# A change to a kernel

A Trainium2 kernel in raw Bass. Each change is traced through the code before it is run; then its result is given, and at the end why.

## The inputs

From the reference program:

~~~python
D_MODEL = 1024
BATCH = 1
SEQ = 512
DEPTH = 2
DEC_BATCH = 8
DEC_SEQ = 4
PAST_LEN = 4096
PAGE_SIZE = 128
N_A_LAYERS = DEPTH // 2
N_B_LAYERS = DEPTH - N_A_LAYERS
CONV_WIDTH = 31
D_FF = 4 * D_MODEL
N_HEADS = 8
QK_NOPE_DIM = 128
QK_ROPE_DIM = 64
V_HEAD_DIM = 128
Q_LORA = 768
KV_LORA = 256
ROPE_BASE = 10000.0
Q_BLOCK = 128
RMS_EPS = 1e-6
LN_EPS = 1e-5
ATTN_SCALE = (QK_NOPE_DIM + QK_ROPE_DIM) ** -0.5
kernel_name = 'yoco_conformer_conv_mla_decoder_step'
_drawn_inputs = setup_inputs
def setup_inputs(seed: int = 0) -> dict:
    key = jax.random.key(seed)
    ks = iter(jax.random.split(key, 40))
    f32 = jnp.float32
    n_pages = PAST_LEN // PAGE_SIZE
    n_used = DEC_BATCH * n_pages
    n_phys = (n_used * 5) // 4
    def nrm(shape, scale):
        return jax.random.normal(next(ks), shape, f32) * scale
    def gain(shape):
        return 1.0 + nrm(shape, 0.05)
    na, nbl = N_A_LAYERS, N_B_LAYERS
    d = D_MODEL
    page_table = jax.random.permutation(next(ks), n_phys)[:n_used].reshape(DEC_BATCH, n_pages).astype(jnp.int32)
    return {
        'x_prompt': nrm((BATCH, SEQ, d), 1.0),
        'x_sample': nrm((DEC_BATCH, DEC_SEQ, d), 1.0),
        'state_conv': nrm((na, DEC_BATCH, CONV_WIDTH - 1, d), 0.5),
        'cache_ckv': nrm((n_phys, PAGE_SIZE, KV_LORA), 1.0),
        'cache_kpe': nrm((n_phys, PAGE_SIZE, QK_ROPE_DIM), 1.0),
        'page_table': page_table,
        'g_mix': gain((DEPTH, d)),
        'g_ffn': gain((DEPTH, d)),
        'w_up': nrm((DEPTH, d, D_FF), d ** -0.5),
        'w_down': nrm((DEPTH, D_FF, d), 0.5 * D_FF ** -0.5),
        'w_pw1': nrm((na, d, 2 * d), d ** -0.5),
        'b_pw1': nrm((na, 2 * d), 0.02),
        'w_dw': nrm((na, CONV_WIDTH, d), CONV_WIDTH ** -0.5),
        'b_dw': nrm((na, d), 0.02),
        'g_cln': gain((na, d)),
        'b_cln': nrm((na, d), 0.02),
        'w_pw2': nrm((na, d, d), d ** -0.5),
        'b_pw2': nrm((na, d), 0.02),
        'g_kv_in': gain((d,)),
        'w_dkv': nrm((d, KV_LORA), d ** -0.5),
        'g_ckv': gain((KV_LORA,)),
        'w_kr': nrm((d, QK_ROPE_DIM), d ** -0.5),
        'w_uk': nrm((KV_LORA, N_HEADS, QK_NOPE_DIM), KV_LORA ** -0.5),
        'w_uv': nrm((KV_LORA, N_HEADS, V_HEAD_DIM), KV_LORA ** -0.5),
        'w_dq': nrm((nbl, d, Q_LORA), d ** -0.5),
        'g_q': gain((nbl, Q_LORA)),
        'w_uq': nrm((nbl, Q_LORA, N_HEADS * QK_NOPE_DIM), Q_LORA ** -0.5),
        'w_qr': nrm((nbl, Q_LORA, N_HEADS * QK_ROPE_DIM), Q_LORA ** -0.5),
        'w_o': nrm((nbl, N_HEADS * V_HEAD_DIM, d), (N_HEADS * V_HEAD_DIM) ** -0.5),
        'g_final': gain((d,)),
    }
def setup_inputs(seed=0):
    import zlib
    import numpy as np
    out = dict(_drawn_inputs(seed))
    spreads = {}
    factors = {'cache_ckv': 2.77,
     'cache_kpe': 5.254,
     'b_pw1': 2.716,
     'b_cln': 4.382,
     'b_pw2': 2.711,
     'g_q': 8.0}
    for name, (base, spread) in spreads.items():
        noise = np.random.default_rng([zlib.crc32(name.encode()), seed]).standard_normal(out[name].shape)
        drawn = base * np.exp(spread * noise) if base else spread * noise
        out[name] = __import__('jax').numpy.asarray(drawn.astype(out[name].dtype))
    for name, factor in factors.items():
        out[name] = (out[name] * factor).astype(out[name].dtype)
    return out
~~~

## The kernel

This version passes the check below. Parts that the changes do not touch are left out, as marked.

~~~python
from contextlib import ExitStack
import concourse.bass as bass
import numpy as np
from concourse import mybir
F32 = mybir.dt.float32
F32R = mybir.dt.float32r
I32 = mybir.dt.int32
ALU = mybir.AluOpType
ACT = mybir.ActivationFunctionType
AX = mybir.AxisListType
P = 128
D = 1024
DC = D // P
NP = 512
NB, NT = 8, 4
NS = NB * NT
T = NP + NS
HALF = T // 2
KH = DC // 2
# ... lines 20 to 22 left out
FB = FF // D
PAIRS = (FB - 1) * DC // 2
TAPS = 31
HIST = TAPS - 1
SB = 32
GROUPS = P // SB
PE_TAPS = 28
# ... lines 30 to 36 stand in the diff
QC, KC = QL // P, KL // P
PAST, PAGE = 4096, 128
PAGES = PAST // PAGE
RPC = 8
CK = P * RPC
CPS = PAST // CK
# ... lines 43 to 45 left out
SETS = 4
SK = CK // 2
NSC = NCH // 2
SPB = CPS // 2
# ... lines 50 to 55 left out
VEC, at = {}, 0
# ... lines 57 to 62 left out
CON, at = {}, 0
# ... lines 64 to 68 left out
    def __init__(self, eng, sem, lag=0, n=0):
        self.eng, self.sem, self.n = eng, sem, n - lag
# ... lines 71 to 78 left out
    units, blocks = [], []
    def block(name, n, k, cols, dmas=1):
# ... lines 81 to 127 left out
        x.after = None if held[x.place] is None else max(held[x.place:x.place + wide])
# ... lines 129 to 140 left out
def decoder_program(nc, xT, hist, vecs, cons, rope_tab, rows0, page_table, cache_ckv, cache_kpe, w_pw1, w_pw2, w_up, w_down,
                    w_dkv, w_kr, w_dq, w_uq, w_qr, w_uk, w_ukT, w_uv, w_o,
                    o_y, o_convp, o_convs, o_ckv, o_kpe):
    units, blocks = plan()
# ... lines 145 to 157 left out
    with ExitStack() as ctx:
        def sb(name, shape, dt=F32, to=ctx):
            return to.enter_context(nc.sbuf_tensor(name, shape, dt))
        def sem(name):
            return ctx.enter_context(nc.semaphore(name))
# ... lines 163 to 165 left out
        wh, wl = sb("wh", [P, 2, D], F32R), sb("wl", [P, 2, D], F32R)
        t0, t1 = sb("t0", [P, T]), sb("t1", [P, T])
        sq = sb("sq", [P, 2, T])
        acc = sb("acc", [P, T])
        rstd = sb("rstd", [P, T])
        vec, con = sb("vec", [P, NVEC]), sb("con", [P, NCON])
        qs = sb("qs", [P, KC + 2, NB, NS])
        eps = sb("eps", [P, 3])
# ... lines 174 to 178 left out
        ps = ctx.enter_context(nc.psum_tensor("ps", [P, 8, 512], F32))
        first_half = ExitStack()
        xh = sb("xh", [P, DC, T], F32R, first_half)
# ... lines 182 to 184 left out
        xl = sb("xl", [P, DC, T], F32R, first_half)
# ... lines 186 to 199 left out
        mean, acc2 = sb("mean", [P, T], F32, conv_mem), sb("acc2", [P, T], F32, conv_mem)
        invd = sb("invd", [P, P], F32, conv_mem)
        sm, var, rs = sb("sm", [P, 5, 2], F32, conv_mem), sb("var", [P, 5], F32, conv_mem), sb("rs", [P, 5], F32, conv_mem)
# ... lines 203 to 245 left out
        yo = sb("yo", [P, DC, T], F32, last_mem)
        last_mem.close()
        s_vec, s_con, s_hist, s_idx, s_att = (sem(n) for n in ("s_vec", "s_con", "s_hist", "s_idx", "s_att"))
        s_x = [sem(f"s_x{i}") for i in range(4)]
        w_in = [sem("w_in0"), sem("w_in1")]
        w_hi, w_lo = sem("w_hi"), sem("w_lo")
        mm, freed = sem("mm"), sem("freed")
        src, hi, lo = sem("src"), sem("hi"), sem("lo")
        t_in, t_sum, t_hi, t_lo = sem("t_in"), sem("t_sum"), sem("t_hi"), sem("t_lo")
        w_sum_dve, w_sum_pool = sem("w_sum_dve"), sem("w_sum_pool")
        u_copy, u_first, u_read = sem("u_copy"), sem("u_first"), sem("u_read")
        sq_src, sq_out, sq_used = sem("sq_src"), sem("sq_out"), sem("sq_used")
        sum_mm, root, recip = sem("sum_mm"), sem("root"), sem("recip")
        setup = sem("setup")
        dve_at, act_at, pool_at = sem("dve_at"), sem("act_at"), sem("pool_at")
        gate_in, gate = sem("gate_in"), sem("gate")
        u_out = sem("u_out")
        diag_out, conv_mm, conv_used = sem("diag_out"), sem("conv_mm"), sem("conv_used")
        part_act, part_dve, fold_mm = sem("part_act"), sem("part_dve"), sem("fold_mm")
        half_sum, half_mm, mean_out = sem("half_sum"), sem("half_mm"), sem("mean_out")
        stat_in, mean_mm, small_mm, var_out, rs_out, rs_mm = (
            sem(n) for n in ("stat_in", "mean_mm", "small_mm", "var_out", "rs_out", "rs_mm"))
        y_in = sem("y_in")
# ... lines 269 to 280 left out
        ko_mm, ko_out = sem("ko_mm"), sem("ko_out")
        n_mm, n_max, n_exp, n_pt, n_out = (sem(n) for n in ("n_mm", "n_max", "n_exp", "n_pt", "n_out"))
        zeros = sem("zeros")
        e_in, e_diff, e_exp, e_wn, e_fold, e_mm, e_out = (
# ... lines 285 to 290 stand in the diff
        ident4 = con[:, CON["ident4"]:CON["ident4"] + SB]
        ident32 = ident4[0:NS, :]
        def V(name, c=0):
            return vec[:, VEC[name] + c:VEC[name] + c + 1]
# ... lines 295 to 298 left out
            return nat[:, m - 2, :] if 2 <= m < CB - 1 else (nat0, nat1, nat6)[min(m, 2)][:, :]
        def rotaries(j):
            m = j % CB
            return kp[:, m - 2, :] if 2 <= m < CB - 1 else (kp0, kp1, kp6)[min(m, 2)][:, :]
# ... lines 303 to 311 stand in the diff
            return ps[:, (near, near + 1, 6, 2 - near, 4, 5, 7)[i], 0:HALF]
        act_of = ((mh, ml), (mh2, ml2))
        wsum = wuv[:, :, :, :].rearrange("p c h m -> p (c h m)").rearrange("p (s k m) -> p s k m", s=4, k=KH)
        S1, S2, S3, S4 = range(4)
        T1, T2, T3, T4N = range(4)
        def f32(ap):
            return ap.bitcast(F32)
        RING = (0, 1, 2, 7)
        SUMS = ps[:, 6:8, 0:HALF]
        def conv_bank(c):
            return 4 if c < DC - 1 else 0
        blocks5 = [slice(j * P, (j + 1) * P) for j in range(4)] + [slice(T - P, T)]
        RSTD = ps[:, 4:6, :].rearrange("p a b -> p (a b)")[:, 0:T]
# ... lines 325 to 328 left out
        TOFF = [0, 4 * P, 7 * P, 9 * P]
        TW = [4 * P, 3 * P, 2 * P, P]
# ... lines 331 to 334 left out
        def weight(w, u):
            un = units[u]
            at = un.place * KH * P
            return w[:, :, :].rearrange("p a b -> p (a b)")[:, at:at + un.nk * un.m].rearrange("p (c m) -> p c m", c=un.nk)
        def weight_raw(u):
            un = units[u]
            if un.kind == "uk":
                return wuk[:, :, un.n, :]
            if un.kind == "uv":
                return wuv[:, :, 2 * un.n:2 * un.n + 2, :].rearrange("p c h m -> p c (h m)")
            if un.kind == "sum":
                return wsum[:, un.c, :, :]
            b = blocks[un.block]
            place = raw[:, un.block % 2, 0:b["k"] * b["cols"]].rearrange("p (c m) -> p c m", c=b["k"])
            return place[:, un.k0:un.k0 + un.nk, un.col:un.col + P]
# ... lines 350 to 353 left out
        NORMS = [DC, DC, DC, DC, KC, QC, DC, DC]
# ... lines 355 to 360 left out
        def _(sp):
# ... lines 362 to 388 left out
            sp.dma_start(vec[:, :], vecs).then_inc(s_vec, 16)
            load(0)
            for i in range(4):
                sp.dma_start(x[:, 2 * i:2 * i + 2, :], xT[:, 2 * i:2 * i + 2, :]).then_inc(s_x[i], 16)
            sp.dma_start(con[:, :], cons).then_inc(s_con, 16)
# ... lines 394 to 396 left out
            sp.dma_start(pt[:, :], page_table).then_inc(s_idx, 16)
            sp.dma_start(r0[:, :], rows0).then_inc(s_idx, 16)
            for n in range(2, MB[0] + FB * DC - 2):
                if n == units[U_PW2].block + 2:
                    sp.wait_ge(state_out, 2)
                    sp.dma_start(o_convp, sc[:, :, :]).then_inc(s_out, 16)
                    sp.dma_start(o_convs, ss_[:, :, :, :]).then_inc(s_out, 16)
                load(n)
            sp.wait_ge(s_out, 32)
            sp.wait_ge(mm, LD[0] - 4)
            sp.dma_start(rope[:, :, :], rope_tab).then_inc(s_att, 16)
            sp.dma_start(wuk[:, :, :, :], w_uk.rearrange("(c p) h d -> p c h d", p=P)).then_inc(s_att, 16)
            load(MB[0] + FB * DC - 2)
            sp.dma_start(wuv[:, :, :, :], w_uv.rearrange("(c p) h v -> p c h v", p=P)).then_inc(s_att, 16)
            sp.dma_start(wukT[:, :, :], w_ukT).then_inc(s_att, 16)
            load(MB[0] + FB * DC - 1)
            for n in range(MB[0] + FB * DC, units[U_WO].block):
                if blocks[n]["name"] == "qr" and blocks[n]["n"] == 0:
                    sp.wait_ge(src, FB * DC + 3)
                    sp.dma_start(o_ckv, kv[:, 0:KC, :]).then_inc(s_out, 16)
                    sp.dma_start(o_kpe, kv[0:ROPE, KC, :]).then_inc(s_out, 16)
                load(n)
            for n in range(units[U_WO].block, len(blocks)):
                load(n)
            for c in range(DC - YP):
                if c < YP:
                    sp.wait_ge(y_out2, c + 1)
                    sp.dma_start(o_y[:, DC - YP + c, :], yo[:, DC - YP + c, :]).then_inc(s_out, 16)
                sp.wait_ge(y_out, c + 1)
                sp.dma_start(o_y[:, c, :], yo[:, c, :]).then_inc(s_out, 16)
            sp.wait_ge(s_out, 64 + 16 * DC)
        @block.gpsimd
        def _(pool):
            pf = nc.gpsimd
            def low(u):
                pool.wait_ge(w_hi, u + 1)
                pf.tensor_tensor(weight(wl, u), weight_raw(u), f32(weight(wh, u)), ALU.subtract).then_inc(w_lo, 1)
            def third_sum(layer, q):
                n = MB[layer] + DC // 2 + 2 * q
                pool.wait_ge(w_in[n % 2], blocks[n]["landed"])
                if q > 0:
                    pool.wait_ge(w_lo, LU[layer] + (q - 1) * PAIR + FACTORS)
                a11, a12, a21, a22 = pair_raw(layer, q)
                pf.tensor_tensor(wsum[:, S3, :, :], a11, a21, ALU.subtract).then_inc(w_sum_pool, 1)
            def fourth_sum(layer, q):
                pool.wait_ge(w_sum_dve, 2 * (layer * PAIRS + q) + 2)
                a11, a12, a21, a22 = pair_raw(layer, q)
                pf.tensor_tensor(wsum[:, S4, :, :], a12, wsum[:, S2, :, :], ALU.subtract).then_inc(w_sum_pool, 1)
            def mlp(layer):
# ... lines 446 to 448 left out
                for q in range(PAIRS):
                    u = LU[layer] + q * PAIR
                    low(u)
                    low(u + 1)
                    fourth_sum(layer, q)
                    for j in range(2, PAIR):
                        low(u + j)
                    if q + 1 < PAIRS:
                        third_sum(layer, q + 1)
                for j in range(DC):
                    low(LD[layer] + j)
            def diagonals(c):
                pool.wait_ge(s_con, 16)
                if c >= 2:
                    pool.wait_ge(conv_mm, c - 1)
                w = vec[:, VEC["w_dw"] + c * TAPS:VEC["w_dw"] + c * TAPS + PE_TAPS]
# ... lines 465 to 471 stand in the diff
            pool.wait_ge(diag_out, 1)
            pool.wait_ge(w_lo, 4)
            pf.memset(qs[64:128, KC, :, :], 0.0).then_inc(zeros, 1)
            pool.wait_ge(zeros, 1)
            pf.memset(qs[0:64, KC + 1, :, :], 0.0).then_inc(zeros, 1)
            pool.wait_ge(zeros, 2)
            pool.wait_ge(s_idx, 32)
            for k in range(CPS):
                pf.tensor_scalar(rows[:, :, k], pt[:, :], float(PAGE // RPC), None, ALU.mult).then_inc(pool_at, 1)
            pool.wait_ge(pool_at, CPS)
            for b in range(NB):
                pf.tensor_tensor(rows[:, b, :], rows[:, b, :], r0[:, :], ALU.add).then_inc(pool_at, 1)
# ... lines 484 to 494 left out
            def gather(j):
                if j >= CB:
                    pool.wait_ge(ko_mm, 1 + (j - CB) // 2 + 1)
                at = rows[:, j // CPS, j % CPS:j % CPS + 1]
# ... lines 499 to 512 left out
            pf.memset(fold_new[:, :, :], 0.0).then_inc(zeros, 1)
            pool.wait_ge(zeros, 3)
            pf.memset(e_g[:, SETS, :, 0], -BIG).then_inc(zeros, 1)
            pool.wait_ge(zeros, 4)
            pf.memset(e_g[:, SETS, :, 1], 0.0).then_inc(zeros, 1)
            pool.wait_ge(zeros, 5)
            low(U_WO)
            low(U_WO + 1)
            pool.wait_ge(pv_mm, NH)
            for j in range(4, NCH):
                gather(j)
            for u in range(U_WO + 2, ML[1]):
# ... lines 525 to 530 stand in the diff
        def _(act):
            af = nc.scalar
            src_, lo_sq, root_in = Seq(act, src), Seq(act, sq_used, 2), Seq(act, sum_mm)
            sq_in, gate_ = Seq(act, sq_src), Seq(act, gate_in)
            own = Seq(act, act_at)
            def load_roots():
                af.activation(eps[:, 2:3], eps[:, 0:1], ACT.Sqrt).then_inc(act_at, 1)
                own()
            def high(u):
                un = units[u]
                if un.kind == "sum":
# ... lines 542 to 551 left out
                af.activation(weight(wh, u), weight_raw(u), ACT.Copy).then_inc(w_hi, 1)
# ... lines 553 to 555 left out
            def split_hi(dst, a, scale=1.0):
                af.activation(dst, a, ACT.Copy, scale=scale).then_inc(hi, 1)
            nsq = [0]
            def square(a):
                lo_sq()
                af.activation(sq[:, nsq[0] % 2, :], a, ACT.Square).then_inc(sq_out, 1)
                nsq[0] += 1
            def root_of(dim, e=0, to=None):
                root_in()
                af.activation(halves(to or rstd[:, :]), SUMS, ACT.Sqrt, bias=eps[:, e:e + 1],
                              scale=1.0 / dim).then_inc(root, 1)
            def rotate(u):
                for k in range(4):
                    to, of = slice(32 * k, 32 * k + 32), slice(32 * (k ^ 1), 32 * (k ^ 1) + 32)
                    a = t0[of, :] if u == U_KR else ps[of, 2 * (u % 2):2 * (u % 2) + 2, 0:HALF]
                    af.activation(t1[to, :] if u == U_KR else halves(t1[to, :]), a, ACT.Copy).then_inc(rot, 1)
            def squares_after(c):
                for k in STAT_AFTER.get(c, ()):
                    sq_in()
                    square(v[:, k, :])
            def partial(c):
                act.wait_ge(conv_mm, c + 1)
                if c > 0:
                    act.wait_ge(fold_mm, c)
                for i in range(2):
                    af.activation(vst[:, i, :], ps[:, conv_bank(c) + i, :], ACT.Copy).then_inc(part_act, 1)
# ... lines 582 to 594 left out
            act.wait_ge(s_con, 16)
            for c in range(DC):
# ... lines 597 to 600 left out
                af.activation(t1[:, :], t1[:, :], ACT.Sigmoid, bias=V("b_pw1", DC + c)).then_inc(gate, 1)
                if c == DC - 1:
                    act.wait_ge(u_out, 2 * DC)
                    af.activation(ss_[:, :, :, :].rearrange("p c b t -> p (c b) t"),
                                  exs[:, :, :, NT:NT + HIST].rearrange("p c b t -> p (c b) t"), ACT.Copy).then_inc(state_out, 1)
                    af.activation(sc[:, :, :], ext[:, :, NP:NP + HIST], ACT.Copy).then_inc(state_out, 1)
                if c > 0:
# ... lines 608 to 615 stand in the diff
            af.activation(rs[:, :], var[:, :], ACT.Sqrt, bias=eps[:, 1:2], scale=1.0).then_inc(root, 1)
            y_ = Seq(act, y_in)
            for c in range(DC):
                y_()
                t = (t0, t1)[c % 2][:, :]
                af.activation(t, t, ACT.Silu, bias=V("b_cln", c), scale=V("g_cln", c)).then_inc(act_at, 1)
                own()
                split_hi(mh[:, c, :], t)
            def new_x(u, dst, g):
                ahead(u)
                c = units[u].n
                act.wait_ge(freed, units[u].done)
# ... lines 628 to 631 left out
            def scaled_x(layer, g, k):
# ... lines 633 to 635 left out
                for e in range(2):
                    c = k + e * KH
                    af.activation(bb[:, k % 2, e, :], x[:, c, :], ACT.Copy, scale=V(g, c)).then_inc(t_in, 1)
            def token_high(layer, k):
                act.wait_ge(t_sum, 4 * (layer * KH + k) + 4)
                af.activation(th[:, k, :, :], tt[:, k % 2, :, :], ACT.Copy).then_inc(t_hi, 1)
            def squared(f, j):
# ... lines 643 to 645 left out
                af.activation(act_of[f % 2][0][:, j, :], t, ACT.Square).then_inc(hi, 1)
# ... lines 647 to 703 left out
            for part in (slice(0, 64), slice(64, P)):
                at = slice(0, 2) if part.start == 0 else slice(2, 4)
# ... lines 706 to 772 left out
            for h in range(NH):
# ... lines 774 to 794 left out
                af.activation(mh[:, h, 0:NP], ps[:, 7, :], ACT.Copy).then_inc(pv_hi, 1)
                if h + 1 < NH and (h + 1) % 2 == 0:
                    rotary_samples((h + 1) // 2)
            def weights_out(b):
                act.wait_ge(e_diff, b + 1)
                af.activation(e_w[:, :, :], e_d[:, :, :], ACT.Exp, scale=SCALE).then_inc(e_exp, 1)
            def folded_out(b):
                act.wait_ge(e_mm, b + 1)
                af.activation(os_[:, :, :, NT * b:NT * b + NT].rearrange("p c h t -> p (c h) t"),
                              FOLDED.rearrange("p (a t) -> p a t", t=NT), ACT.Copy).then_inc(e_out, 1)
            def probs_out(i):
                act.wait_ge(kp_mm, i + 1)
                af.activation(pts[:, :, :].rearrange("p a b -> p (a b)"), ps[:, 5, :], ACT.Copy).then_inc(kp_out, 1)
# ... lines 808 to 813 left out
            af.activation(pn[:, :, :].rearrange("p a b -> p (a b)"), ps[0:NS, 5, 0:2 * P], ACT.Copy).then_inc(n_out, 1)
# ... lines 815 to 827 left out
            af.activation(mh[:, :, NP:T], ps[:, 5, 0:NH * NS].rearrange("p (h s) -> p h s", s=NS), ACT.Copy).then_inc(s_hi, 1)
            for c in range(DC):
                new_x(U_WO + c, xh2, "g_ffn1")
            mlp(1, "g_ffn1")
            for c in range(DC):
                u = LD[1] + c
                ahead(u)
# ... lines 835 to 841 stand in the diff
            hi_, sq_, root_, own = Seq(dve, hi), Seq(dve, sq_out), Seq(dve, root), Seq(dve, dve_at)
            nsq = [0]
            def link(ins):
                ins.then_inc(dve_at, 1)
                own()
            nlo = [0]
            def low(dst, a, high, scale=None):
                nlo[0] += 1
                hi_()
                if scale is None:
                    df.tensor_tensor(dst, a, f32(high), ALU.subtract).then_inc(lo, 1)
                else:
                    df.scalar_tensor_tensor(dst, a, scale, f32(high), ALU.mult, ALU.subtract).then_inc(lo, 1)
            def low_done():
                dve.wait_ge(lo, nlo[0])
            def add_square(begin):
                sq_()
                a = sq[:, nsq[0] % 2, :]
                if begin:
                    df.tensor_copy(acc[:, :], a).then_inc(sq_used, 1)
                else:
                    df.tensor_tensor(acc[:, :], acc[:, :], a, ALU.add).then_inc(sq_used, 1)
                nsq[0] += 1
                dve.wait_ge(sq_used, nsq[0])
            def reciprocal(to=None):
                root_()
                r = to or rstd[:, :]
                link(df.reciprocal(r, r))
            def scaled(u, dst):
                dve.wait_ge(mm, u + 1)
                df.tensor_tensor(halves(dst), acc_of(u), halves(rstd[:, :]), ALU.mult).then_inc(freed, 1)
                dve.wait_ge(freed, units[u].done)
            df.memset(eps[:, 0:1], RMS_EPS).then_inc(setup, 1)
            df.memset(eps[:, 1:2], LN_EPS).then_inc(setup, 1)
            link(df.memset(ext[:, :, 0:HIST], 0.0))
            link(df.memset(invd[:, :], 1.0 / D))
# ... lines 878 to 883 stand in the diff
            dve.wait_ge(s_hist, 16)
            dve.wait_ge(s_con, 16)
            def gates(c):
                dve.wait_ge(mm, 2 * c + 2)
                df.tensor_tensor(halves(t1[:, :]), acc_of(2 * c + 1), halves(rstd[:, :]), ALU.mult).then_inc(gate_in, 1)
                dve.wait_ge(gate_in, c + 1)
                dve.sem_inc(freed, 1)
            def gated(c):
                dve.wait_ge(gate, c + 1)
                df.scalar_tensor_tensor(ext[:, c, HIST:], t0[:, 0:NP], V("b_pw1", c), t1[:, 0:NP], ALU.add, ALU.mult).then_inc(u_out, 1)
                df.scalar_tensor_tensor(exs[:, c, :, HIST:], t0[:, NP:T].rearrange("p (b t) -> p b t", t=NT), V("b_pw1", c),
                                        t1[:, NP:T].rearrange("p (b t) -> p b t", t=NT), ALU.add, ALU.mult).then_inc(u_out, 1)
                dve.wait_ge(u_out, 2 * c + 2)
            def sample_taps(c):
                w = vec[:, VEC["w_dw"] + c * TAPS:VEC["w_dw"] + (c + 1) * TAPS].unsqueeze(1).to_broadcast([P, NB, TAPS])
                for t in range(NT):
                    df.tensor_tensor(tap[:, :, t, :], exs[:, c, :, t:t + TAPS], w, ALU.mult).then_inc(dve_at, 1)
# ... lines 901 to 904 left out
            def dve_taps(c):
                dst = v[:, c, 0:NP]
                for k in range(PE_TAPS, TAPS):
                    w, a = V("w_dw", c * TAPS + k), ext[:, c, k:k + NP]
                    if k == PE_TAPS:
                        link(df.tensor_scalar(dst, a, w, V("b_dw", c), ALU.mult, ALU.add))
                    else:
                        link(df.scalar_tensor_tensor(dst, a, w, dst, ALU.mult, ALU.add))
            def partial(c):
                dve.wait_ge(conv_mm, c + 1)
                if c > 0:
                    dve.wait_ge(fold_mm, c)
                for i in range(2, GROUPS):
                    df.tensor_copy(vst[:, i, :], ps[:, conv_bank(c) + i, :]).then_inc(part_dve, 1)
            def finish(c):
# ... lines 920 to 925 stand in the diff
                else:
                    link(df.tensor_tensor(total, total, a, ALU.add))
            def square_to(total, begin):
                sq_()
                a = sq[:, nsq[0] % 2, :]
                if begin:
                    df.tensor_copy(total, a).then_inc(sq_used, 1)
                else:
                    df.tensor_tensor(total, total, a, ALU.add).then_inc(sq_used, 1)
                nsq[0] += 1
                dve.wait_ge(sq_used, nsq[0])
            def statistics(c):
                if c < EARLY:
                    add_to(acc[:, :], v[:, c, :], c == 0)
                    if c == EARLY - 1:
                        dve.sem_inc(half_sum, 1)
                    return
                for k in STAT_AFTER[c]:
                    df.tensor_tensor(v[:, k, :], v[:, k, :], mean[:, :], ALU.subtract).then_inc(sq_src, 1)
                    nsub[0] += 1
                    dve.wait_ge(sq_src, nsub[0])
                    add_to(acc[:, :], v[:, k, :], k == 0)
                    square_to(acc2[:, :], k == 0)
            nsub = [0]
# ... lines 950 to 953 left out
            for c in range(DC):
                if c + 1 < DC:
                    scaled(2 * c + 2, t0[:, :])
                if c == EARLY + 1:
                    dve.wait_ge(half_mm, 1)
                    df.tensor_scalar(halves(mean[:, :]), SUMS, 1.0 / (EARLY * P), None, ALU.mult).then_inc(mean_out, 1)
                    dve.wait_ge(mean_out, 1)
                if 0 < c < DC - 1:
                    finish(c - 1)
                if c + 1 < DC:
                    gates(c + 1)
# ... lines 965 to 998 stand in the diff
                    normed_v(c + 1)
                low(ml[:, c, :], (t0, t1)[c % 2][:, :], mh[:, c, :])
            def new_x(u, dst, high, g, bias=None):
                c = units[u].n
                dve.wait_ge(mm, u + 1)
                if bias is None:
                    df.tensor_tensor(halves(x[:, c, :]), acc_of(u), halves(x[:, c, :]), ALU.add).then_inc(freed, 1)
                else:
                    df.scalar_tensor_tensor(halves(x[:, c, :]), acc_of(u), V(bias, c), halves(x[:, c, :]), ALU.add, ALU.add).then_inc(freed, 1)
                dve.wait_ge(freed, units[u].done)
                low(dst[:, c, :], x[:, c, :], high[:, c, :], V(g, c))
                add_square(c == 0)
            dve.wait_ge(s_out, 32)
            for c in range(DC):
                new_x(U_PW2 + c, xl, xh, "g_ffn0", "b_pw2")
            def relu(dst, a, scale, sem_=None):
                ins = df.scalar_tensor_tensor(dst, a, 0.0, scale, ALU.max, ALU.mult)
# ... lines 1016 to 1019 left out
            def down(u, c):
                dve.wait_ge(mm, u + 1)
                df.tensor_tensor(halves(x[:, c, :]), acc_of(u), halves(x[:, c, :]), ALU.add).then_inc(freed, 1)
            def token_sums(layer, k):
# ... lines 1024 to 1028 left out
                df.tensor_tensor(tt[:, i, T1, :], near[:, TB], near[:, TA], ALU.subtract).then_inc(t_sum, 1)
                df.tensor_tensor(tt[:, i, T3, :], far[:, TB], near[:, TB], ALU.subtract).then_inc(t_sum, 1)
                dve.wait_ge(t_sum, 4 * n + 1)
                df.tensor_tensor(tt[:, i, T2, :], far[:, TB], tt[:, i, T1, :], ALU.subtract).then_inc(t_sum, 1)
                dve.wait_ge(t_sum, 4 * n + 3)
                df.tensor_tensor(tt[:, i, T4N, :], far[:, TA], tt[:, i, T2, :], ALU.subtract).then_inc(t_sum, 1)
            def token_low(layer, k):
                dve.wait_ge(t_hi, layer * KH + k + 1)
                df.tensor_tensor(tl[:, k, :, :], tt[:, k % 2, :, :], f32(th[:, k, :, :]), ALU.subtract).then_inc(t_lo, 1)
# ... lines 1038 to 1226 left out
            def collect(b):
# ... lines 1228 to 1230 left out
                at, g = SPB * (b % 2), NS * (b % SETS)
# ... lines 1232 to 1243 left out
            def weights(b):
# ... lines 1245 to 1253 left out
                df.tensor_scalar(wn[:, :, :], e_w[:, :, :], e_m[:, 2:3], None, ALU.mult).then_inc(e_wn, 1)
# ... lines 1255 to 1262 left out
            df.tensor_scalar(nmxn[:, :], stn[:, :, 0], -SCALE, None, ALU.mult).then_inc(n_max, 2)
            keys(0, (3, 5, 7, 9))
            for i in range(NSC):
# ... lines 1266 to 1268 left out
                df.tensor_scalar(nmx[:, i % SETS:i % SETS + 1], m, -SCALE, None, ALU.mult).then_inc(ks_max, 1)
# ... lines 1270 to 1283 left out
            df.tensor_tensor(ml[:, :, NP:T], ps[:, 5, 0:NH * NS].rearrange("p (h s) -> p h s", s=NS), f32(mh[:, :, NP:T]), ALU.subtract).then_inc(s_lo, 1)
            for c in range(DC):
                new_x(U_WO + c, xl2, xh2, "g_ffn1")
            mlp(1, FB * DC + 3 + NH // 2)
            for c in range(DC):
# ... lines 1289 to 1300 stand in the diff
            lo_, root_ = Seq(pe, lo), Seq(pe, root, 1)
# ... lines 1302 to 1310 stand in the diff
                cols = cols or [(h, slice(h * HALF, (h + 1) * HALF), HALF) for h in range(2)]
# ... lines 1312 to 1320 stand in the diff
                nsum[0] += 1
                pe.wait_ge(sq_used, sum(NORMS[:nsum[0]]))
                root_()
                for h in range(2):
                    m = tf.matmul(ps[:, 6 + h, 0:HALF], ones, acc[:, h * HALF:(h + 1) * HALF], start=True, stop=True)
                m.then_inc(sum_mm, 1)
            def query_sums():
                nsum[0] += 1
                pe.wait_ge(sq_used, sum(NORMS[:nsum[0]]))
                root_()
                for i in range(4):
                    tf.matmul(ps[:, 6, i:i + 1], acc[:, i * P:(i + 1) * P], ones[:, 0:1], start=True, stop=True)
                tf.matmul(ps[:, 6, 4:4 + NS], ones, acc[:, NP:T], start=True, stop=True).then_inc(sum_mm, 1)
            def run(u0, n, ah, al, fresh=True):
                for j in range(n):
                    product(u0 + j, ah, al, fresh and j == 0)
                    if j == 0:
                        sums()
            def tap_products(c):
                pe.wait_ge(diag_out, c + 1)
                pe.wait_ge(u_out, 2 * (c + 1))
                if 0 < c < DC - 1:
                    pe.wait_ge(conv_used, c)
# ... lines 1344 to 1350 stand in the diff
                            part = slice(SB * i, SB * (i + 1))
                            m = tf.matmul(ps[SB * j:SB * (j + 1), conv_bank(c) + i, :], diag[part, c % 2, s + j, :], ext[part, c, s + j:s + j + NP],
                                          start=(s == 0), stop=(s == PE_TAPS - GROUPS))
                m.then_inc(conv_mm, 1)
            def fold_products(c):
                pe.wait_ge(part_act, 2 * (c + 1))
                pe.wait_ge(part_dve, 2 * (c + 1))
                for i in range(GROUPS):
                    m = tf.matmul(ps[SB * i:SB * (i + 1), conv_bank(c), :], ident4, vst[:, i, :], start=True, stop=True)
                m.then_inc(fold_mm, 1)
            def total(matrix, a):
                for h in range(2):
                    m = tf.matmul(ps[:, 6 + h, 0:HALF], matrix, a[:, h * HALF:(h + 1) * HALF], start=True, stop=True)
                return m
            def product_pair(u, ah, al):
                def chunk(w_, k):
                    for n, (w, a) in enumerate(((wh, ah), (wh, al), (wl, ah))):
                        for h in range(2):
                            m = tf.matmul(ps[:, 2 * (w_ % 2) + h, 0:HALF], weight(w, w_)[:, k, :], a[:, k, h * HALF:(h + 1) * HALF],
                                          start=(k == 0 and n == 0), stop=(k == DC - 1 and n == 2))
                    return m
                begin(u)
                begin(u + 1)
# ... lines 1374 to 1378 left out
                    if k >= LAG:
                        chunk(u + 1, k - LAG)
                for k in range(DC - LAG, DC):
# ... lines 1382 to 1393 stand in the diff
                    total(ones, acc).then_inc(half_mm, 1)
                if 0 < c < DC - 1:
                    fold_products(c - 1)
                if c + 1 < DC:
# ... lines 1398 to 1413 stand in the diff
            for j in range(5):
                at = slice(0, P) if j < 4 else slice(P - NS, P)
                m = tf.matmul(RSTD[:, j * P:j * P + (P if j < 4 else NS)], rs[:, j:j + 1].to_broadcast([P, P]), ident[:, at],
                              start=True, stop=True)
            m.then_inc(rs_mm, 1)
            product_pair(U_PW2, mh, ml)
            for c in range(2, DC):
                product(U_PW2 + c, mh, ml)
            def factor(u, i, ah, al, part):
                pe.wait_ge(w_lo, u + i + 1)
                hw, lw = weight(wh, u + i), weight(wl, u + i)
                for k in range(KH):
                    for n, (w, a) in enumerate(((hw, ah), (hw, al), (lw, ah))):
                        m = tf.matmul(factor_out(u, i), w[:, k, :], part(a, k), start=(k == 0 and n == 0), stop=(k == KH - 1 and n == 2))
                m.then_inc(mm, 1)
            def down_half(u, ah, al):
                k0 = units[u].k0
                pe.wait_ge(w_lo, u + 1)
                if k0 == 0:
                    pe.wait_ge(freed, units[u].out - 1)
# ... lines 1434 to 1513 left out
            def turned(h):
                pe.wait_ge(pr_out, 4 * h + 4)
                for j in range(4):
                    for i in range(j, 4):
                        at = (3 * P if j == 3 else 0) + (i - j) * P
                        at = at - P if j == 3 else at
# ... lines 1520 to 1523 left out
            def outputs(h):
                pe.wait_ge(freed, units[UV[h // 2][1]].done)
                for j in range(4):
                    if j < 3:
                        pe.wait_ge(pt_lo, 3 * h + j + 1)
                    at = slice(TOFF[j], TOFF[j] + TW[j])
# ... lines 1530 to 1612 left out
            def folded(b):
# ... lines 1614 to 1616 left out
                for c in range(KC):
                    cols = slice(c * P, (c + 1) * P)
# ... lines 1619 to 1680 left out
            for h in range(NH):
                for k in range(KC):
                    m = tf.matmul(ps[:, 5, h * NS:(h + 1) * NS], wuv[:, k, h, :], os_[:, k, h, :], start=(k == 0), stop=(k == KC - 1))
            m.then_inc(s_mm, 1)
            out_first(U_WO + 1, range(DC))
            pe.wait_ge(s_lo, 1)
            for c in range(2):
                out_second(U_WO + c)
# ... lines 1689 to 1695 stand in the diff
    import concourse.bacc as bacc
    from concourse.bass_utils import run_bass_kernel_spmd as run_kernel
    n = np.asarray
    features = lambda a: n(a).reshape(-1, P).T
    tokens = np.concatenate([n(x_prompt)[0], n(x_sample).reshape(NS, D)], 0)
# ... lines 1701 to 1738 left out
~~~

## The check

Each version is built for the chip and then run in the instruction-level simulator with its race detector on. The run must end, and the outputs must be finite and agree with the reference within bounds. A version can fail by a data race, a semaphore race, a deadlock, NaN or inf, wrong values, a read of memory that it has not written, or a refusal by the build. The simulator fills memory that was never written with NaN and refuses most reads of bytes that still belong to an earlier tile.

## Change 1, to the kernel above

~~~diff
--- before.py
+++ after.py
@@ -30,7 +30,7 @@
 EARLY = 2
 STAT_AFTER = {2: (0, 2), 3: (1, 3), 4: (4,), 5: (5,), 6: (6,), 7: (7,)}
 LAG = 3
-YP = 3
+YP = 2
 NH = 8
 ROPE = 64
 QL, KL = 768, 256
@@ -285,6 +285,7 @@
             sem(n) for n in ("e_in", "e_diff", "e_exp", "e_wn", "e_fold", "e_mm", "e_out"))
         s_mm, s_hi, s_lo = sem("s_mm"), sem("s_hi"), sem("s_lo")
         y_out, y_out2, s_out = sem("y_out"), sem("y_out2"), sem("s_out")
+        f_mm, f_sum, f_root, f_recip = (sem(n) for n in ("f_mm", "f_sum", "f_root", "f_recip"))
         ident = con[:, CON["ident"]:CON["ident"] + P]
         ones = con[:, CON["ones"]:CON["ones"] + P]
         cos, sin = rope[:, 0, :], rope[:, 1, :]
@@ -303,9 +304,10 @@
         mask_new = con[:, CON["maskn"]:CON["maskn"] + 2 * NS].rearrange("p (a b) -> p a b", a=2)
         def halves(ap):
             return ap.rearrange("p (a b) -> p a b", a=2)
+        def bank_of(u):
+            return 4 if u == 2 else 2 * (units[u].out % 2)
         def acc_of(u):
-            b = 2 * (units[u].out % 2)
-            return ps[:, b:b + 2, 0:HALF]
+            return ps[:, bank_of(u):bank_of(u) + 2, 0:HALF]
         TA, TB = slice(0, HALF), slice(HALF, T)
         def factor_out(u, i):
             near = 2 * (units[u].out % 2)
@@ -465,7 +467,7 @@
                 pf.tensor_tensor(diag[:, c % 2, :, :], ident4.unsqueeze(1).to_broadcast([P, PE_TAPS, SB]),
                                  w.unsqueeze(2).to_broadcast([P, PE_TAPS, SB]), ALU.mult).then_inc(diag_out, 1)
             low(0)
-            low(1)
+            pool.wait_ge(w_lo, 2)
             low(2)
             low(3)
             diagonals(0)
@@ -525,6 +527,7 @@
                 low(u)
             mlp(1)
             pool.wait_ge(recip, 1)
+            pool.wait_ge(y_in, 2 * DC)
             for c in range(DC - YP, DC):
                 pf.tensor_tensor(yo[:, c, :], yo[:, c, :], rstd[:, :], ALU.mult).then_inc(y_out2, 1)
         @block.scalar
@@ -608,8 +611,8 @@
                     partial(c - 1)
                 squares_after(c - 2)
             load_roots()
+            squares_after(DC - 2)
             partial(DC - 1)
-            squares_after(DC - 2)
             squares_after(DC - 1)
             root_in()
             act.wait_ge(var_out, 1)
@@ -835,7 +838,10 @@
                 act.wait_ge(freed, units[u].done)
                 square(x[:, c, :])
                 af.activation(yo[:, c, :], x[:, c, :], ACT.Copy, scale=V("g_final", c)).then_inc(y_in, 1)
-            root_of(D)
+            act.wait_ge(f_sum, 1)
+            af.activation(t0[:, 16:21], t0[:, 0:5], ACT.Sqrt, bias=eps[:, 0:1], scale=1.0 / D).then_inc(f_root, 1)
+            act.wait_ge(f_mm, 3)
+            af.activation(rstd[:, :], RSTD, ACT.Copy).then_inc(recip, 1)
         @block.vector
         def _(dve):
             df = nc.vector
@@ -878,6 +884,9 @@
             dve.wait_ge(s_vec, 16)
             for c in range(DC):
                 low(xl[:, c, :], x[:, c, :], xh[:, c, :], V("g_mix0", c))
+            dve.wait_ge(w_lo, 1)
+            dve.wait_ge(w_hi, 2)
+            df.tensor_tensor(weight(wl, 1), weight_raw(1), f32(weight(wh, 1)), ALU.subtract).then_inc(w_lo, 1)
             for c in range(DC):
                 add_square(c == 0)
             reciprocal()
@@ -920,6 +929,8 @@
                 dve.wait_ge(fold_mm, c + 1)
                 df.tensor_tensor(v[:, c, 0:NP], v[:, c, 0:NP], ps[:, conv_bank(c), :], ALU.add).then_inc(conv_used, 1)
                 dve.wait_ge(conv_used, c + 1)
+            def shifted(c):
+                link(df.tensor_tensor(v[:, c, :], v[:, c, :], mean[:, :], ALU.subtract))
             def add_to(total, a, begin):
                 if begin:
                     link(df.tensor_copy(total, a))
@@ -965,34 +976,47 @@
                     gated(c + 1)
                     sample_taps(c + 1)
                 dve_taps(c)
-                partial(c)
-                if c == DC - 1:
-                    finish(c - 1)
-                if c > 0:
-                    statistics(c - 1)
-            finish(DC - 1)
-            statistics(DC - 1)
+                if c < DC - 1:
+                    partial(c)
+                    if c > 0:
+                        statistics(c - 1)
+            k = DC - 2
+            finish(k)
+            df.tensor_tensor(v[:, k, :], v[:, k, :], mean[:, :], ALU.subtract).then_inc(sq_src, 1)
+            nsub[0] += 1
+            dve.wait_ge(sq_src, nsub[0])
+            shifted(DC - 1)
+            add_to(acc[:, :], v[:, k, :], False)
+            partial(DC - 1)
+            square_to(acc2[:, :], False)
             dve.sem_inc(stat_in, 1)
+            dve.wait_ge(fold_mm, DC)
+            df.tensor_tensor(v[:, DC - 1, 0:NP], v[:, DC - 1, 0:NP], ps[:, conv_bank(DC - 1), :], ALU.add).then_inc(sq_src, 1)
+            dve.wait_ge(small_mm, 1)
+            link(df.tensor_copy(sm[:, :, :], ps[:, 5, 0:10].rearrange("p (a b) -> p a b", b=2)))
             def centred(c):
                 df.tensor_tensor(halves(v[:, c, :]), halves(v[:, c, :]), SUMS, ALU.subtract).then_inc(sq_src, 1)
             dve.wait_ge(mean_mm, 1)
-            for c in range(3):
+            for c in range(2):
                 centred(c)
-            dve.wait_ge(small_mm, 1)
-            link(df.tensor_scalar(sm[:, :, :], ps[:, 4, 0:10].rearrange("p (a b) -> p a b", b=2), 1.0 / D, None, ALU.mult))
+            dve.wait_ge(small_mm, 2)
+            dve.sem_inc(sq_used, 1)
+            nsq[0] += 1
+            link(df.tensor_tensor(sm[:, :, :], ps[:, 4, 0:10].rearrange("p (a b) -> p a b", b=2), sm[:, :, :], ALU.add))
             link(df.tensor_tensor(var[:, :], sm[:, :, 0], sm[:, :, 0], ALU.mult))
             df.tensor_tensor(var[:, :], sm[:, :, 1], var[:, :], ALU.subtract).then_inc(var_out, 1)
-            for c in range(3, 5):
-                centred(c)
+            centred(2)
             root_()
             df.reciprocal(rs[:, :], rs[:, :]).then_inc(rs_out, 1)
-            for c in range(5, DC):
+            for c in range(3, DC - 1):
                 centred(c)
-            dve.wait_ge(rs_mm, 1)
-            dve.wait_ge(sq_src, 2 * DC)
             def normed_v(c):
                 df.tensor_tensor((t0, t1)[c % 2][:, :], v[:, c, :], RSTD, ALU.mult).then_inc(y_in, 1)
+            dve.wait_ge(rs_mm, 1)
+            dve.wait_ge(sq_src, 2 * DC - 1)
             normed_v(0)
+            centred(DC - 1)
+            dve.wait_ge(sq_src, 2 * DC)
             for c in range(DC):
                 if c + 1 < DC:
                     low_done()
@@ -1289,12 +1313,18 @@
                 u = LD[1] + c
                 dve.wait_ge(mm, u + 1)
                 df.tensor_tensor(halves(x[:, c, :]), acc_of(u), halves(x[:, c, :]), ALU.add).then_inc(freed, 1)
-                add_square(c == 0)
+                if c < DC - 1:
+                    add_square(c == 0)
+            dve.wait_ge(f_mm, 1)
+            link(df.tensor_copy(t0[:, 0:5], ps[:, 7, 0:5]))
+            dve.wait_ge(f_mm, 2)
+            df.tensor_tensor(t0[:, 0:5], ps[:, 6, 0:5], t0[:, 0:5], ALU.add).then_inc(f_sum, 1)
+            dve.wait_ge(f_root, 1)
+            df.reciprocal(t0[:, 16:21], t0[:, 16:21]).then_inc(f_recip, 1)
             dve.wait_ge(y_in, 2 * DC)
-            reciprocal()
-            dve.sem_inc(recip, 1)
+            dve.wait_ge(f_mm, 3)
             for c in range(DC - YP):
-                df.tensor_tensor(yo[:, c, :], yo[:, c, :], rstd[:, :], ALU.mult).then_inc(y_out, 1)
+                df.tensor_tensor(yo[:, c, :], yo[:, c, :], RSTD, ALU.mult).then_inc(y_out, 1)
         @block.tensor
         def _(pe):
             tf = nc.tensor
@@ -1302,9 +1332,9 @@
             nsum = [0]
             def begin(u):
                 pe.wait_ge(w_lo, u + 1)
-                if units[u].out >= 2:
+                if units[u].out > 2:
                     pe.wait_ge(freed, units[u].out - 1)
-            def product(u, ah, al, fresh=False, cols=None):
+            def product(u, ah, al, fresh=False, cols=None, norm_at=None):
                 begin(u)
                 hw, lw = weight(wh, u), weight(wl, u)
                 nk = units[u].nk
@@ -1312,9 +1342,12 @@
                 for k in range(nk):
                     if fresh:
                         lo_()
+                    if k == norm_at:
+                        pe.wait_ge(s_con, 16)
+                        sums()
                     for n, (w, a) in enumerate(((hw, ah), (hw, al), (lw, ah))):
                         for bank, part, width in cols:
-                            m = tf.matmul(ps[:, 2 * (u % 2) + bank, 0:width], w[:, k, :], a[:, k, part],
+                            m = tf.matmul(ps[:, bank_of(u) + bank, 0:width], w[:, k, :], a[:, k, part],
                                           start=(k == 0 and n == 0), stop=(k == nk - 1 and n == 2))
                 m.then_inc(mm, 1)
             def sums():
@@ -1344,7 +1377,7 @@
                 if c == DC - 1:
                     pe.wait_ge(freed, 2 * DC)
                 for s in range(0, PE_TAPS, GROUPS):
-                    if c == DC - 1 and s == 2 * GROUPS:
+                    if c == DC - 1 and s == 4 * GROUPS:
                         fold_products(c - 1)
                     for i in range(GROUPS):
                         for j in range(GROUPS):
@@ -1382,12 +1415,10 @@
                     m = chunk(u + 1, k)
                 m.then_inc(mm, 1)
             product(0, xh, xl, True)
-            pe.wait_ge(s_con, 16)
-            sums()
             product(1, xh, xl)
             for c in range(DC):
                 if c + 1 < DC:
-                    product(2 * c + 2, xh, xl)
+                    product(2 * c + 2, xh, xl, norm_at=2 if c == 0 else None)
                 if c == EARLY + 1:
                     pe.wait_ge(half_sum, 1)
                     pe.wait_ge(part_dve, 2 * c)
@@ -1398,16 +1429,28 @@
                     product(2 * c + 3, xh, xl)
                 if c == 0:
                     root_()
+                    pe.wait_ge(freed, 3)
                 if c == EARLY + 1:
                     pe.wait_ge(mean_out, 1)
                 tap_products(c)
             fold_products(DC - 1)
+            def mean_part(a, begin, end):
+                for h in range(2):
+                    m = tf.matmul(ps[:, 6 + h, 0:HALF], invd[:, :], a[:, h * HALF:(h + 1) * HALF], start=begin, stop=end)
+                return m
+            def small_part(bank, at, a):
+                for j, b in enumerate(blocks5):
+                    m = tf.matmul(ps[:, bank, at + 2 * j:at + 2 * j + 1], a[:, b], invd[:, 0:1], start=True, stop=True)
+                return m
             pe.wait_ge(stat_in, 1)
-            total(invd[:, :], acc).then_inc(mean_mm, 1)
-            for j, b in enumerate(blocks5):
-                for e, a in enumerate((acc, acc2)):
-                    m = tf.matmul(ps[:, 4, 2 * j + e:2 * j + e + 1], a[:, b], ones[:, 0:1], start=True, stop=True)
-            m.then_inc(small_mm, 1)
+            mean_part(acc, True, False)
+            small_part(5, 0, acc)
+            small_part(5, 1, acc2).then_inc(small_mm, 1)
+            pe.wait_ge(sq_src, DC)
+            mean_part(v[:, DC - 1, :], False, True).then_inc(mean_mm, 1)
+            small_part(4, 0, v[:, DC - 1, :])
+            pe.wait_ge(sq_out, 2 * DC)
+            small_part(4, 1, sq[:, (2 * DC - 1) % 2, :]).then_inc(small_mm, 1)
             nsum[0] += 1
             pe.sem_inc(sum_mm, 1)
             pe.wait_ge(rs_out, 1)
@@ -1689,7 +1732,20 @@
             for c in range(2, DC):
                 product(U_WO + c, mh, ml)
             mlp(1, xh2, xl2)
-            sums()
+            def last_sums(bank, a):
+                for j, b in enumerate(blocks5):
+                    m = tf.matmul(ps[:, bank, j:j + 1], a[:, b], ones[:, 0:1], start=True, stop=True)
+                m.then_inc(f_mm, 1)
+            pe.wait_ge(sq_used, sum(NORMS) - 1)
+            last_sums(7, acc)
+            pe.wait_ge(sq_out, sum(NORMS))
+            last_sums(6, sq[:, (sum(NORMS) - 1) % 2, :])
+            pe.wait_ge(f_recip, 1)
+            for j in range(5):
+                at = slice(0, P) if j < 4 else slice(P - NS, P)
+                m = tf.matmul(RSTD[:, j * P:j * P + (P if j < 4 else NS)], t0[:, 16 + j:17 + j].to_broadcast([P, P]), ident[:, at],
+                              start=True, stop=True)
+            m.then_inc(f_mm, 1)
 def kernel(x_prompt, x_sample, state_conv, cache_ckv, cache_kpe, page_table, g_mix, g_ffn, w_up, w_down,
            w_pw1, b_pw1, w_dw, b_dw, g_cln, b_cln, w_pw2, b_pw2, g_kv_in, w_dkv, g_ckv, w_kr, w_uk, w_uv,
            w_dq, g_q, w_uq, w_qr, w_o, g_final):
~~~

### Trace

1. Hunks in order.
 - `YP = 2`: the last two chunks of yo go to Pool.
 - Semaphores f_mm, f_sum, f_root, f_recip are added.
 - `bank_of(u)`: unit 2 accumulates in banks 4-5, others in 2*(out%2).
 - Pool: `low(1)` becomes a wait for w_lo 2, and a wait on y_in is added. DVE does unit 1's subtraction.
 - ACT: `squares_after(DC - 2)` moves before `partial(DC - 1)`. The tail uses t0[:,16:21], and rstd is copied from RSTD.
 - DVE: `shifted`, a new end of the convolution (sm, acc, acc2, v, banks 0, 4, 5, sq_src, sq_used), and a new tail (t0, banks 4-7).
 - PE: `out > 2`, `norm_at`, the fold at s == 4*GROUPS, a wait for freed 3, `mean_part`, `small_part`, `last_sums`, and products of reciprocal columns with ident into RSTD.

2. Can w_lo be met out of order now that two engines increment it? Pool's low(0) brings 1. DVE waits for w_lo 1 and w_hi 2, then brings 2. Pool waits for 2 before low(2). PE's wait for 1 can only be met by unit 0 and its wait for 2 only by unit 1. The chain is total. The raw weights DVE reads had landed before ACT's high(1), which w_hi 2 covers.

3. Unit 2 in banks 4-5. `out > 2` drops its wait, and neither bank has an earlier user. Unit 3 (bank 2) waits for freed 2, after unit 1. Unit 4 (bank 0) waits for freed 3, after unit 0. tap_products(0) writes banks 4-7; `pe.wait_ge(freed, 3)` follows DVE's scaled(2), and root_() covers ACT's read of 6-7. These banks are covered.

4. `norm_at=2` puts sums() inside product(2), between matmuls into banks 4-5, with output in banks 6-7. Its start flag clears bits only in its own bank. Could ACT reach root_of before high(2) and so hang PE? That order lies in lines 582 to 594, left out, so it stays open.

5. End of the convolution, ACT and DVE. statistics(0..5) gives sq_src 6. Subtracting mean from v[6] gives 7, and ACT squares it into the 15th square. shifted(7) is linked. partial(7) waits for conv_mm 8, which PE reaches after fold 6 at s = 16 of 0..24. fold 7 then gives fold_mm 8, and the add into v[7] gives sq_src 8. ACT: squares_after(6), partial(7), squares_after(7), each fed by DVE in that order. No cycle appears.

6. Statistics on PE. After stat_in 1, acc starts a group in banks 6-7 and leaves it open. small_part writes bank 5 at columns 0..9. sq_src 8 lets v[7] finish the group, with no other write to 6-7 between. Bank 4 takes v[7] and the 16th square, from slot (2*8-1)%2 = 1 after sq_out 16. sm = bank 5 copy + bank 4, both scaled by 1/D through invd, so var keeps its meaning. finish(6)'s read of bank 4 precedes stat_in.

7. Bookkeeping of the skipped square. Before, DVE consumed 8 + 8 squares with `sq_()` then `nsq[0] += 1` each. Now the 16th goes to PE, and DVE runs `dve.wait_ge(small_mm, 2)`, `dve.sem_inc(sq_used, 1)`, `nsq[0] += 1`. sq_used becomes 16 and nsq 16, so ACT's slot release is right. Does `sq_` advance as well? `sq_` is `Seq(dve, sq_out)`, whose own n is set in `__init__`. Its call body is left out, but its use (one call per item, `lag` subtracted from n) only makes sense as a count per call. Calls so far: 8 + 6 + 1 = 15. No line of the hunk calls it for the 16th.

8. Follow the next call. In new_x(U_PW2 + 0), DVE runs add_square: `sq_()` waits for sq_out 16, already met, while the operand is slot 16%2 = 0, which the 17th square fills. The wait should have been for 17. `low` before it waits on hi, and ACT's order of split and square there is in lines 628 to 631, left out; if the square came first it might be covered by chance.

9. The last norm shows both sides in print. ACT: `act.wait_ge(freed, units[u].done)`, `square(x[:, c, :])`. DVE: the add into x increments freed, then `add_square(c == 0)`. Earlier norms kept the lag of one, so at c = 0, with sum(NORMS) = 56 and 48 squares before, DVE waits for sq_out 48, met by the preceding norm, and reads slot 0. ACT writes slot 0 as square 49 only after that same freed increment. No semaphore orders the write before the read. At c = 3 the wait is for 51, the read is slot 1, and square 52 is what writes it. At c = 6 it repeats with 54 against 55. DVE's stale read would also put old squares in the sums, but the unordered access is met first.

10. Tail waits otherwise. PE waits for sq_used 55, reached since nsq was bumped, and sq_out 56, slot 55%2 = 1. f_mm goes 1, 2, 3; bank 7 is copied at 1, bank 6 read at 2. ACT reads t0[:,0:5] after f_sum, and PE reads t0[:,16:21] after f_recip. Pool's YP chunks wait for recip and y_in 16, which covers ACT's yo writes.

11. RSTD at the end: ACT's `af.activation(rstd[:, :], RSTD, ACT.Copy)` and DVE's `yo * RSTD` both start on f_mm 3, and both read banks 4-5 with nothing between them. The Trainium skill's PSUM page says two engines on one bank and quadrant collide even when both only read. That is a second unordered pair, of the same class.

12. Weighing: the missing `sq_()` is a certain loss of order on every schedule, from the first square after the convolution or at the latest in the final norm. The RSTD reads come later and are of the same kind. A hang through the unseen ACT order is only possible. The forecast is that the race detector will report an unordered access, most likely ACT's square against DVE's add on sq.

Verdict before the run: it fails with a data race (chance of passing: 6 in 100).

### Result

The version failed with a data race.

~~~text
RaceCondition: Single-core race (core 0)
READ(sq) without proper synchronization with prior op WRITE(sq) which is Activation instruction #91, but this READ is only synchronized with Activation instructions through #90.
Prior Instruction I-1657 : ACT Activation wait:S[sq_used]>=15 out=[dt.float32@sq_set:[[1088, 128], [1, 544]]] in=[dt.float32@x_set:[[4352, 128], [1, 544]], 0, 1, 0] func=ActivationFunctionType.Square  update:S[sq_out]++1
Current Instruction I-4123 : DVE TensorCopy wait:S[sq_out]>=16 out=[dt.float32@acc_set:[[544, 128], [1, 544]]] in=[dt.float32@sq_set:[[1088, 128], [1, 544]]]  update:S[sq_used]++1
  F
~~~

## Trying a fix

Steps 7 to 9 found it: the 16th square gets no `sq_()`, so DVE's TensorCopy I-4123 waits for sq_out 16 while square 17, I-1657 (its own wait is sq_used 15), fills the slot it reads. A repair supplies that call beside `nsq[0] += 1`; step 11's RSTD reads also need an order.

~~~diff
--- before.py
+++ after.py
@@ -1001,4 +1001,5 @@
                 centred(c)
             dve.wait_ge(small_mm, 2)
+            sq_()
             dve.sem_inc(sq_used, 1)
             nsq[0] += 1
@@ -1324,4 +1325,5 @@
             dve.wait_ge(y_in, 2 * DC)
             dve.wait_ge(f_mm, 3)
+            dve.wait_ge(recip, 1)
             for c in range(DC - YP):
                 df.tensor_tensor(yo[:, c, :], yo[:, c, :], RSTD, ALU.mult).then_inc(y_out, 1)
~~~

The extra call waits for sq_out 16, already needed before small_mm 2, so it cannot hang; the next wait becomes 17 and the last norm's start at 49. DVE's final products now follow ACT's copy of RSTD, and ACT waits there only for f_mm 3, so no cycle forms. sq_used still reaches 55 for PE. The remaining risk is a fault in left-out lines, such as ACT's order around high(2). Chance of passing: 87 in 100.

The patched version passed the check.

The run confirms that the patched version passes the check; it was not run on a chip. The added `sq_()` cures the reported fault and gives up nothing, since its wait for 16 is already met. `dve.wait_ge(recip, 1)` was not tested alone. It gives up the overlap of ACT's copy of RSTD with DVE's final products, and it keeps the two engines' reads of those banks apart.

## Why change 1 failed

The deciding rule is in the Trainium skill's architecture page: engines run independently and are ordered only by semaphores. The slot index alone therefore protects nothing; the count that `sq_()` waits for must belong to the square in that slot.

Before the change the same `add_square` lines were safe, because all sixteen squares of the first two norms went through `sq_()`. On a chip DVE could begin the next sum with the fifteenth square, left in slot 0.

The trace in hindsight. Steps 7 and 8 decided it. Step 7 read the count per call of `Seq` without its left-out body; the message's wait for `sq_out` 16 on the read of square 17 bears it out. The result settles step 8's doubt about the left-out split and square: nothing there ordered the pair. Step 9's later cases, at squares 49, 52 and 55, follow from the same count; no run reported them.

Step 5 is wrong in "each fed by DVE in that order": ACT's `partial(7)` waits on `conv_mm` 8 and `fold_mm` 7, both from PE. Its order still holds. Step 10's reason for `sq_used` 55, "since nsq was bumped", is also wrong: `nsq` picks the slot and sets the count that DVE itself waits for on `sq_used`, but it is `dve.sem_inc(sq_used, 1)` that raises the semaphore. The value it gives is right.

Step 4's doubt about a hang rested on left-out lines; the patched version ran to its end, so no hang lies there.

Step 11's second fault, ACT and DVE both reading RSTD after `f_mm` 3, was reported by no run. It is a bank collision between two reads, not a read that may come before its write, so steps 11 and 12 are wrong to put it in the class of the race on `sq`. In the patched version DVE reads it only after `recip` 1, which ACT's copy raises, so the two reads no longer overlap. No run shows whether the check would have reported them.

To carry over. When a change takes one item of a counted stream away from its usual consumer, check that every counter of that consumer advances: the slot index, the release semaphore and the Seq that counts its waits. If only the first two advance, the later waits are each one item short.
